# Reordering of the attention projection units in the mix phase, with a new fill table and symbolic operand waits

A Trainium2 kernel in raw Bass, reviewed for correctness before it was run.

## The reference

~~~python
import jax, jax.numpy as jnp
from jax import lax
import numpy as np
D_MODEL = 1024
BATCH = 1
SEQ = 512
DEPTH = 1
HEAD_DIM = 64
SB_HEADS = 8
DIL_GROUPS = ((128, 1), (512, 4), (2048, 16))
DIL_KV_HEADS = 4
DIL_Q_HEADS = DIL_KV_HEADS * len(DIL_GROUPS)
D_FF = 2816
ROPE_THETA = 10000.0
RMS_EPS = 1e-6
Q_BLOCK = 128
SB_W = SB_HEADS * HEAD_DIM
DQ_W = DIL_Q_HEADS * HEAD_DIM
DKV_W = DIL_KV_HEADS * HEAD_DIM
IN_SIZES = (SB_W, SB_W, SB_W, DQ_W, DKV_W, DKV_W, 2 * D_MODEL)
IN_WIDTH = SB_W * 3 + DQ_W + 2 * DKV_W + 2 * D_MODEL
kernel_name = "hybrid_stickbreak_dilated_macaron"
def rmsnorm(x, g):
    xf = x.astype(jnp.float32)
    y = xf * lax.rsqrt(jnp.mean(xf * xf, axis=-1, keepdims=True) + RMS_EPS)
    return (y * g.astype(jnp.float32)).astype(x.dtype)
def swiglu(h, w1, w3, w2):
    return (jax.nn.silu(h @ w1) * (h @ w3)) @ w2
def split_heads(t, n):
    b, s, _ = t.shape
    return t.reshape(b, s, n, HEAD_DIM).transpose(0, 2, 1, 3)
def merge_heads(t):
    b, h, s, dh = t.shape
    return t.transpose(0, 2, 1, 3).reshape(b, s, h * dh)
def rope(t):
    s, dh = t.shape[2], t.shape[3]
    half = dh // 2
    inv_freq = ROPE_THETA ** (-jnp.arange(half, dtype=jnp.float32) / half)
    ang = jnp.arange(s, dtype=jnp.float32)[:, None] * inv_freq[None, :]
    cos, sin = jnp.cos(ang), jnp.sin(ang)
    tf = t.astype(jnp.float32)
    t1, t2 = tf[..., :half], tf[..., half:]
    out = jnp.concatenate([t1 * cos - t2 * sin, t2 * cos + t1 * sin], axis=-1)
    return out.astype(t.dtype)
def stick_breaking_attention(q, k, v):
    s_len = q.shape[2]
    scale = HEAD_DIM ** -0.5
    outs = []
    for i in range(s_len // Q_BLOCK):
        t0, end = i * Q_BLOCK, (i + 1) * Q_BLOCK
        qb, kb, vb = q[:, :, t0:end], k[:, :, :end], v[:, :, :end]
        z = jnp.einsum('bhqd,bhkd->bhqk', qb, kb).astype(jnp.float32) * scale
        t_pos = t0 + jnp.arange(Q_BLOCK)[:, None]
        s_pos = jnp.arange(end)[None, :]
        strict = s_pos < t_pos
        log_not = jnp.where(strict, jax.nn.log_sigmoid(-z), 0.0)
        between = lax.cumsum(log_not, axis=3, reverse=True) - log_not
        a = jnp.where(strict, jnp.exp(jax.nn.log_sigmoid(z) + between), 0.0)
        outs.append(jnp.einsum('bhqk,bhkd->bhqd', a.astype(vb.dtype), vb))
    return jnp.concatenate(outs, axis=2)
def dilated_window_attention(q, k, v):
    b, _, s_len, dh = q.shape
    n_groups = len(DIL_GROUPS)
    nb = s_len // Q_BLOCK
    scale = HEAD_DIM ** -0.5
    qg = q.reshape(b, n_groups, DIL_KV_HEADS, nb, Q_BLOCK, dh).transpose(3, 1, 0, 2, 4, 5)
    def block(args):
        qblk, t0 = args
        t_pos = t0 + jnp.arange(Q_BLOCK)
        outs, lses = [], []
        for g, (window, dil) in enumerate(DIL_GROUPS):
            m = jnp.arange(window // dil + 1)
            idx = t_pos[:, None] - dil * m[None, :]
            valid = idx >= 0
            idx = jnp.maximum(idx, 0)
            kg = jnp.take(k, idx, axis=2)
            vg = jnp.take(v, idx, axis=2)
            sc = jnp.einsum('bhqd,bhqmd->bhqm', qblk[g], kg).astype(jnp.float32) * scale
            sc = jnp.where(valid, sc, -jnp.inf)
            mx = jnp.max(sc, axis=-1, keepdims=True)
            e = jnp.exp(sc - mx)
            den = jnp.sum(e, axis=-1, keepdims=True)
            p = e / den
            outs.append(jnp.einsum('bhqm,bhqmd->bhqd', p.astype(vg.dtype), vg).astype(jnp.float32))
            lses.append(mx + jnp.log(den))
        alpha = jax.nn.softmax(jnp.stack(lses), axis=0)
        return jnp.sum(alpha * jnp.stack(outs), axis=0).astype(v.dtype)
    t0s = jnp.arange(nb, dtype=jnp.int32) * Q_BLOCK
    o = lax.map(block, (qg, t0s))
    return o.transpose(1, 2, 0, 3, 4).reshape(b, DIL_KV_HEADS, s_len, dh)
def setup_inputs(seed: int = 0) -> dict:
    key = jax.random.key(seed)
    ks = jax.random.split(key, 20)
    def w(k, shape, fan_in):
        return jax.random.normal(k, shape, jnp.float32) * fan_in ** -0.5
    def gain(k, shape):
        return 1.0 + 0.05 * jax.random.normal(k, shape, jnp.float32)
    L = DEPTH
    return {
        "x": jax.random.normal(ks[0], (BATCH, SEQ, D_MODEL), jnp.float32),
        "g_ffn1": gain(ks[1], (L, D_MODEL)),
        "w1_a": w(ks[2], (L, D_MODEL, D_FF), D_MODEL),
        "w3_a": w(ks[3], (L, D_MODEL, D_FF), D_MODEL),
        "w2_a": w(ks[4], (L, D_FF, D_MODEL), D_FF),
        "g_mix": gain(ks[5], (L, D_MODEL)),
        "w_in": w(ks[6], (L, D_MODEL, IN_WIDTH), D_MODEL),
        "b_gate": 0.01 * jax.random.normal(ks[7], (L, 2 * D_MODEL), jnp.float32),
        "w_sb_out": w(ks[8], (L, SB_W, D_MODEL), SB_W),
        "w_dil_out": w(ks[9], (L, DKV_W, D_MODEL), DKV_W),
        "w_o": w(ks[10], (L, D_MODEL, D_MODEL), D_MODEL),
        "g_ffn2": gain(ks[11], (L, D_MODEL)),
        "w1_b": w(ks[12], (L, D_MODEL, D_FF), D_MODEL),
        "w3_b": w(ks[13], (L, D_MODEL, D_FF), D_MODEL),
        "w2_b": w(ks[14], (L, D_FF, D_MODEL), D_FF),
        "g_final": gain(ks[15], (D_MODEL,)),
    }
def reference(x, g_ffn1, w1_a, w3_a, w2_a, g_mix, w_in, b_gate, w_sb_out, w_dil_out, w_o,
              g_ffn2, w1_b, w3_b, w2_b, g_final):
    split_points = [int(p) for p in np.cumsum(IN_SIZES)[:-1]]
    for l in range(DEPTH):
        h = rmsnorm(x, g_ffn1[l])
        x = x + 0.5 * swiglu(h, w1_a[l], w3_a[l], w2_a[l])
        h = rmsnorm(x, g_mix[l])
        proj = h @ w_in[l]
        q_sb, k_sb, v_sb, q_dl, k_dl, v_dl, gate_pre = jnp.split(proj, split_points, axis=-1)
        gates = jax.nn.sigmoid(gate_pre + b_gate[l])
        g_sb, g_dl = gates[..., :D_MODEL], gates[..., D_MODEL:]
        y_sb = stick_breaking_attention(split_heads(q_sb, SB_HEADS), split_heads(k_sb, SB_HEADS),
                                        split_heads(v_sb, SB_HEADS))
        y_sb = merge_heads(y_sb) @ w_sb_out[l]
        y_dl = dilated_window_attention(rope(split_heads(q_dl, DIL_Q_HEADS)),
                                        rope(split_heads(k_dl, DIL_KV_HEADS)),
                                        split_heads(v_dl, DIL_KV_HEADS))
        y_dl = merge_heads(y_dl) @ w_dil_out[l]
        x = x + (g_sb * y_sb + g_dl * y_dl) @ w_o[l]
        h = rmsnorm(x, g_ffn2[l])
        x = x + 0.5 * swiglu(h, w1_b[l], w3_b[l], w2_b[l])
    return rmsnorm(x, g_final)
_drawn_inputs = setup_inputs
def setup_inputs(seed=0):
    import zlib
    import numpy as np
    out = dict(_drawn_inputs(seed))
    spreads = {}
    factors = {'b_gate': 31.981, 'g_ffn2': 3.006}
    for name, (base, spread) in spreads.items():
        noise = np.random.default_rng([zlib.crc32(name.encode()), seed]).standard_normal(out[name].shape)
        drawn = base * np.exp(spread * noise) if base else spread * noise
        out[name] = __import__('jax').numpy.asarray(drawn.astype(out[name].dtype))
    for name, factor in factors.items():
        out[name] = (out[name] * factor).astype(out[name].dtype)
    return out
~~~

## The kernel before

This version passed the check below.

Parts that the change does not touch are left out, as marked.

~~~python
from contextlib import ExitStack
import numpy as np
import concourse.bass as bass
from concourse import mybir
P = 128
SEQ = 512
D = 1024
KD = D // P
FF = 2816
NF = FF // P
CHUNKS = ((0, 8), (8, 8), (16, 6))
HD = 64
SB_PAIRS = 4
DL_PAIRS = 2
NG = 3
DIL = 4
BLK = SEQ // P
EPS = 1e-6
NEG = -1e30
RING = 4
FFN_UNITS = 3 * NF + 2
FFN_A = 0
MIX = 2 * NF + len(CHUNKS) * KD
MIX_UNITS = 3 * SB_PAIRS + (NG + 2) * DL_PAIRS
GATE = MIX + MIX_UNITS
END = GATE + KD
WO = END + 3 * KD
FFN_B = WO + KD
UNITS = FFN_B + 2 * NF + len(CHUNKS) * KD
DL_FILL = (2, 1, 2, 1, 2, 1, 2, 2, 1, 2, 1, 2, 1, 2, 1, 2)
START_STEPS = ([("x", 0)] + [("w", (u, 0)) for u in range(RING)] + [("x", k) for k in range(1, KD // 2)]
               + [("w", (0, 1)), ("sq", 0), ("sq", 1)] + [("x", k) for k in range(KD // 2, KD)]
               + [("sq", 2), ("w", (1, 1)), ("sq", 3), ("sq", 4), ("w", (2, 1)), ("sq", 5), ("sq", 6),
                  ("w", (3, 1)), ("sq", 7)])
END_COLS = ((0, 1024), (1024, 512), (1536, 256))
SB_BANKS = (((1, 0), (3, 384)), ((2, 0),), ((0, 0),))
SB_WIDTH = (512, 256, 512)
SB_AT = (0, 512, 768)
def chunk_base(base, c):
    return base + sum(2 * n + KD for _, n in CHUNKS[:c])
def unit_width(u):
    for base in (FFN_A, FFN_B):
        for c, (_, n) in enumerate(CHUNKS):
            at = chunk_base(base, c) + 2 * n
            if at <= u < at + KD:
                return n * P
    if END <= u < WO:
        return END_COLS[(u - END) % 3][1]
    return KD * P
def sb_block(i):
    for b, parts in enumerate(SB_BANKS):
        for blk, col in parts:
            if blk == i:
                return b, col
def mix_schedule():
    s = []
    held = []
    halves = [(half, u) for u in range(MIX, END) for half in ("Ua", "Ub")]
    def fill(n):
        for _ in range(n):
            half, u = halves.pop(0)
            s.append((half, u))
            if half == "Ua" and MIX < u <= GATE:
                s.append(("fin", u - 1))
            if half == "Ub" and u >= GATE:
                held.append(u)
        if ("dpv", 1) in s:
            while held:
                s.append(("gate", held.pop(0)))
    fill(2)
    s.append(("norm", 1))
    fill(4)
    s.append(("scores", 0))
    for h in range(2 * SB_PAIRS):
        wide = h // 2 == SB_PAIRS - 1
        fill(3 if wide else 2)
        if h:
            s.append(("y", h - 1))
        s.append(("suffix", h))
        fill(2 if wide else 1)
        s.append(("scores", h + 1) if h + 1 < 2 * SB_PAIRS else ("dscores", (0, 0)))
        s.append(("pv", h))
    blocks = [(j, r) for j in range(2 * DL_PAIRS) for r in range(DIL)]
    for n, (j, r) in enumerate(blocks):
        fill(DL_FILL[n] - 1)
        if n == 0:
            s.append(("y", 2 * SB_PAIRS - 1))
        if n + 1 < len(blocks):
            s.append(("dscores", blocks[n + 1]))
        s.append(("dadd", (j, r)))
        fill(1)
        if r == 0 and j:
            s.append(("dpv", j - 1))
        s.append(("dturn", (j, r)))
        s.append(("dlo", (j, r)))
        if r == 0 and j:
            s.append(("dy", j - 1))
    s.append(("dpv", 2 * DL_PAIRS - 1))
    fill(len(halves))
    s.append(("dy", 2 * DL_PAIRS - 1))
    return s
MIX_STEPS = mix_schedule()
FINS = [w for kind, w in MIX_STEPS if kind == "fin"]
def mix_kind(u):
    n = u - MIX
    if n < 3 * SB_PAIRS:
        return ("q", "k", "v")[n % 3], n // 3, 0
    n -= 3 * SB_PAIRS
    g = n % (NG + 2)
    return ("rq" if g < NG else ("rk", "rv")[g - NG]), n // (NG + 2), min(g, NG - 1)
ROPES = [u for u in FINS if mix_kind(u)[0] in ("rq", "rk")]
TURNED = [u for u in FINS if mix_kind(u)[0] in ("v", "rv")]
def build(nc, A, out):
    F32, F32R, BF16 = mybir.dt.float32, mybir.dt.float32r, mybir.dt.bfloat16
    ALU, ACT, AX = mybir.AluOpType, mybir.ActivationFunctionType, mybir.AxisListType
    ctx = ExitStack()
    with ctx:
        def sb(name, shape, dt=F32, where=ctx):
            return where.enter_context(nc.sbuf_tensor(name, shape, dt))
        def sem(name):
            return ctx.enter_context(nc.semaphore(name))
        x = sb("x", [P, KD, SEQ])
        xg_hi = sb("xg_hi", [P, KD, SEQ], F32R)
        xg_lo = sb("xg_lo", [P, KD, SEQ], F32R)
        w_raw = sb("w_raw", [P, RING, KD * P])
        w_hi = sb("w_hi", [P, RING, KD * P], F32R)
        w_lo = sb("w_lo", [P, RING, KD * P], F32R)
        rstd = sb("rstd", [P, SEQ])
        gains = sb("gains", [P, 4, KD])
        bias = sb("bias", [P, 2, KD])
        hbias = sb("hbias", [P, 2, KD])
        ones = sb("ones", [P, P])
        cos = sb("cos", [P, SEQ])
        sin = sb("sin", [P, SEQ])
        identf = sb("identf", [P, P])
        tri = sb("tri", [P, P], F32R)
# ... lines 137 to 158 left out
        with ExitStack() as mix:
            ys_hi = sb("ys_hi", [P, SB_PAIRS, SEQ], F32R, mix)
            ys_lo = sb("ys_lo", [P, SB_PAIRS, SEQ], F32R, mix)
            yd_hi = sb("yd_hi", [P, DL_PAIRS, SEQ], F32R, mix)
            yd_lo = sb("yd_lo", [P, DL_PAIRS, SEQ], F32R, mix)
            with ExitStack() as att:
                raw = sb("raw", [P, 2, SEQ], F32, att)
# ... lines 166 to 174 left out
                dq_lo, dk_hi, dk_lo, dv_hi, dv_lo = ([None, None] for _ in range(5))
                def dl_buffers(jp, where):
                    dq_hi[jp] = sb(f"dq_hi{jp}", [P, NG, SEQ], F32R, where)
                    dq_lo[jp] = sb(f"dq_lo{jp}", [P, NG, SEQ], F32R, where)
                    dk_hi[jp] = sb(f"dk_hi{jp}", [P, SEQ], F32R, where)
                    dk_lo[jp] = sb(f"dk_lo{jp}", [P, SEQ], F32R, where)
                    dv_hi[jp] = sb(f"dv_hi{jp}", [P, DIL, P], F32R, where)
                    dv_lo[jp] = sb(f"dv_lo{jp}", [P, DIL, P], F32R, where)
                with ExitStack() as s:
                    sq_hi = sb("sq_hi", [P, 2, SEQ], F32R, s)
# ... lines 185 to 197 left out
        acc = [ctx.enter_context(nc.psum_tensor(f"acc{i}", [P, SEQ], F32)) for i in range(RING)]
        pair_bank = ctx.enter_context(nc.psum_tensor("pair_bank", [P, 2 * SEQ], F32))
        bank = [pair_bank[:, 0:SEQ], pair_bank[:, SEQ:2 * SEQ]]
        bank += [ctx.enter_context(nc.psum_tensor(f"bank{i}", [P, SEQ], F32))[:] for i in (2, 3)]
# ... lines 202 to 232 left out
        op_hi_done = sem("op_hi_done")
        op_lo_done = sem("op_lo_done")
        z_done = sem("z_done")
        soft_step = sem("soft_step")
# ... lines 237 to 261 left out
        N_CONST = 9
        def half_cols(half):
            return slice(half * KD * P // 2, (half + 1) * KD * P // 2)
        def reads(u0, i):
            n = len([u for u in range(u0 % RING, u0, RING) if not MIX <= u < GATE])
            return n + i
        block = ctx.enter_context(nc.Block())
        @block.sync
        def _(sp):
            def load(u0, i, src):
# ... lines 272 to 274 left out
                sp.dma_start(w_raw[:, s, 0:src.shape[-1]], src).then_inc(w_loaded[s], 16)
            def ffn(base, w13, w2, first):
                for c, (f0, n) in enumerate(CHUNKS):
                    u = chunk_base(base, c)
                    i0 = 0
                    if first and c == 0:
                        i0 = 1
                    if i0 == 1:
# ... lines 283 to 303 left out
            ffn(FFN_A, A["w13a"], A["w2a"], True)
            with sp.Fori(0, (MIX_UNITS - 2) // 4) as i:
                for j in range(4):
                    load(MIX + j, i, A["wmix"][4 * i + j])
            for u in range(GATE - 2, GATE):
                load(u, 0, A["wmix"][u - MIX])
            with sp.Fori(0, KD // 4) as i:
                for j in range(4):
# ... lines 312 to 325 left out
        def _(act):
# ... lines 327 to 339 left out
            def up_pair(base, fbase, c, i, tail, n_norm=None):
                for j in (0, 1):
# ... lines 342 to 345 left out
                    for v in ahead:
                        split_hi(v, i, unit_width(v) if tail else KD * P)
                    if n_norm is not None and j == 0:
                        rms(n_norm)
                        act.preload_act_table_set("silu_and_others")
# ... lines 351 to 354 left out
            def ffn(base, fb, n_norm, n_next):
                for c, (f0, n) in enumerate(CHUNKS):
                    u = chunk_base(base, c)
                    lastpair = 1 if c == len(CHUNKS) - 1 else 0
                    lo = 1 if c == 0 else 0
                    if lo:
# ... lines 361 to 367 left out
                    for m in range(KD):
                        if u + m + 2 < UNITS:
                            split_hi(u + m + 2, 0, unit_width(u + m + 2))
                        if c == len(CHUNKS) - 1:
                            if m == 0:
                                act.preload_act_table_set("sqrt_and_others")
# ... lines 374 to 390 left out
            for kind, w in MIX_STEPS:
# ... lines 392 to 399 left out
                    act.activation(gsb[:, w - GATE, :], gsb[:, w - GATE, :], ACT.Tanh, scale=0.5,
                                   bias=hbias[:, 0, w - GATE:w - GATE + 1]).then_inc(gate_done, 1)
                elif kind == "fin":
                    what, pair, g = mix_kind(w)
                    n = w - MIX
                    if what in "qk":
                        act.wait_ge(raw_done, n + 1)
                        dst = (sq_hi if what == "q" else sk_hi)[:, pair % 2, :]
                        src = raw[:, w % 2, :]
                    elif what in ("rq", "rk"):
                        act.wait_ge(rope_step, 2 * (ROPES.index(w) + 1))
                        dst = dq_hi[pair][:, g, :] if what == "rq" else dk_hi[pair][:]
                        src = roped[:]
                    else:
                        act.wait_ge(turned, TURNED.index(w) + 1)
                        if what == "v":
                            dst = sv_hi[:, pair % 2, :, :]
                            src = acc[w % RING][:].rearrange("p (b c) -> p b c", b=BLK)
                        else:
                            dst = dv_hi[pair][:]
                            src = acc[w % RING][:].rearrange("p (b c) -> p b c", b=DIL)
                    if what == "q" or what == "k":
                        if pair >= 2 and what == "q":
                            act.wait_ge(z_done, 3 * (2 * pair - 2))
                    if what == "v" and pair >= 2:
                        act.wait_ge(pv_done, 2 * pair - 2)
                    if what == "rq" and g == 0 and pair == 1:
                        act.wait_ge(pv_done, 2 * SB_PAIRS)
                    act.activation(dst, src, ACT.Copy).then_inc(op_hi_done, 1)
                elif kind == "scores":
                    for b in range(3):
                        t = 3 * w + b
                        e = ebuf[:, SB_AT[b]:SB_AT[b] + SB_WIDTH[b]]
                        act.wait_ge(z_done, t + 1)
                        if w:
                            act.wait_ge(a_split, 3 * (w - 1) + b + 1)
                        act.activation(e, bank[b][:, 0:SB_WIDTH[b]], ACT.Abs).then_inc(soft_step, 1)
                        act.wait_ge(soft_step, 3 * t + 1)
                        act.activation(e, e, ACT.Exp, scale=-1.0).then_inc(soft_step, 1)
                        act.wait_ge(soft_step, 3 * t + 2)
                        act.activation(e, e, ACT.Ln, bias=1.0).then_inc(soft_step, 1)
                elif kind == "suffix":
                    if w == 2 * SB_PAIRS - 1:
                        act.preload_act_table_set("exp_and_others")
                    for b in range(3):
                        act.wait_ge(suffix_done, 3 * w + b + 1)
                        act.activation(ebuf[:, SB_AT[b]:SB_AT[b] + SB_WIDTH[b]], bank[b][:, 0:SB_WIDTH[b]],
                                       ACT.Exp).then_inc(a_done, 1)
                elif kind == "y":
                    rows = slice(HD * (w % 2), HD * (w % 2) + HD)
                    act.wait_ge(pv_done, w + 1)
                    act.activation(ys_hi[rows, w // 2, :], bank[3][rows, :], ACT.Copy).then_inc(ys_hi_done, 1)
                elif kind == "dscores":
# ... lines 453 to 456 left out
                    if n == 0:
                        act.wait_ge(pv_done, 2 * SB_PAIRS)
                    act.activation(prob[:, n % 2, :], pair_bank[:, 0:6 * P], ACT.Exp,
                                   bias=stats[:, n % 2, 1:2], scale=HD ** -0.5,
                                   accum_out=stats[:, n % 2, 2:3]).then_inc(p_done, 1)
                elif kind == "dturn":
                    j, r = w
                    n = DIL * j + r
                    act.wait_ge(pt_turned, n + 1)
                    if r == 0 and j:
                        act.wait_ge(dpv_done, j)
                    act.activation(pT_hi[:, :, r * P:(r + 1) * P], bank[2].rearrange("p (b c) -> p b c", b=DIL),
# ... lines 469 to 487 left out
            for m in range(KD):
# ... lines 489 to 492 left out
                square(m, 2)
            ffn(FFN_B, NF, 2, 3)
            act.wait_ge(mean_done, 4)
            act.activation(col[:], col[:], ACT.Sqrt).then_inc(rms_done, 1)
        @block.vector
        def _(dve):
# ... lines 499 to 523 left out
            def up_pair(base, fbase, c, i, tail, n_norm=None):
                for j in (0, 1):
# ... lines 526 to 529 left out
                    for v in ahead:
                        split_lo(v, i, unit_width(v) if tail else KD * P)
                    if n_norm is not None and j == 0:
                        norm(n_norm)
                    for t, dst in ((0, gate), (1, up)):
# ... lines 535 to 543 left out
            def update_x(u, m, scale):
                s = u % RING
                dve.wait_ge(unit_done, u + 1)
                dve.scalar_tensor_tensor(x[:, m, :], acc[s][:], scale, x[:, m, :], ALU.mult,
                                         ALU.add).then_inc(acc_read[s], 1)
                return s, reads(u, 0)
            def ffn(base, fb, n_norm, n_next):
                for c, (f0, n) in enumerate(CHUNKS):
                    u = chunk_base(base, c)
                    lastpair = 1 if c == len(CHUNKS) - 1 else 0
                    lo = 1 if c == 0 else 0
                    if lo:
# ... lines 556 to 562 left out
                    for m in range(KD):
                        if u + m + 2 < UNITS:
                            split_lo(u + m + 2, 0, unit_width(u + m + 2))
                        s, before = update_x(u + m, m, 0.5)
                        if c == len(CHUNKS) - 1:
                            if n_next < 3:
                                dve.wait_ge(acc_read[s], before + 1)
# ... lines 570 to 572 left out
            def take_out(w):
                what, pair, g = mix_kind(w)
                if w - 2 >= MIX:
                    dve.wait_ge(op_lo_done, w - 2 - MIX + 1)
                dve.wait_ge(unit_done, w + 1)
                if what == "q":
                    dve.scalar_tensor_tensor(raw[:, w % 2, :], acc[w % RING][:], HD ** -0.5, rstd[:], ALU.mult,
                                             ALU.mult).then_inc(raw_done, 1)
                elif what == "rv":
                    dve.tensor_tensor(raw[:, w % 2, :].rearrange("c (r p) -> c p r", r=DIL),
                                      acc[w % RING][:].rearrange("c (p r) -> c p r", r=DIL),
# ... lines 584 to 606 left out
            for kind, w in MIX_STEPS:
                if kind == "Ua":
                    split_lo(w + 2, 0, unit_width(w + 2))
                elif kind == "norm":
                    norm(w)
                    take_out(MIX)
                elif kind == "gate":
                    dve.wait_ge(unit_done, w + 1)
# ... lines 615 to 617 left out
                elif kind == "Ub":
                    if MIX < w < GATE:
                        take_out(w)
                elif kind == "fin":
                    what, pair, g = mix_kind(w)
                    n = w - MIX
                    fin = n + 1
                    src = raw[:, w % 2, :]
                    if what in "qk":
                        hi, lo = (sq_hi, sq_lo) if what == "q" else (sk_hi, sk_lo)
                        dve.wait_ge(op_hi_done, fin)
                        dve.tensor_tensor(lo[:, pair % 2, :], src, hi[:, pair % 2, :].bitcast(F32),
                                          ALU.subtract).then_inc(op_lo_done, 1)
                    elif what in ("rq", "rk"):
                        t = ROPES.index(w)
                        if t:
                            dve.wait_ge(op_lo_done, n)
                        dve.wait_ge(raw_done, fin)
                        dve.tensor_tensor(rope1[:], src, cos[:], ALU.mult).then_inc(rope_step, 1)
                        dve.wait_ge(rope_step, 2 * t + 1)
                        dve.wait_ge(rotated, 4 * (t + 1))
                        dve.tensor_tensor(roped[:].rearrange("c (r p) -> c p r", r=DIL),
                                          rope1[:].rearrange("c (p r) -> c p r", r=DIL),
                                          rope2[:].rearrange("c (p r) -> c p r", r=DIL),
                                          ALU.add).then_inc(rope_step, 1)
                        hi = dq_hi[pair][:, g, :] if what == "rq" else dk_hi[pair][:]
                        lo = dq_lo[pair][:, g, :] if what == "rq" else dk_lo[pair][:]
                        dve.wait_ge(rope_step, 2 * t + 2)
                        dve.wait_ge(op_hi_done, fin)
                        dve.tensor_tensor(lo, roped[:], hi.bitcast(F32), ALU.subtract).then_inc(op_lo_done, 1)
                    elif what == "v":
                        dve.wait_ge(op_hi_done, fin)
                        dve.tensor_tensor(sv_lo[:, pair % 2, :, :],
                                          acc[w % RING][:].rearrange("p (b c) -> p b c", b=BLK),
                                          sv_hi[:, pair % 2, :, :].bitcast(F32), ALU.subtract).then_inc(op_lo_done, 1)
                    else:
                        dve.wait_ge(op_hi_done, fin)
                        dve.tensor_tensor(dv_lo[pair][:], acc[w % RING][:].rearrange("p (b c) -> p b c", b=DIL),
                                          dv_hi[pair][:].bitcast(F32), ALU.subtract).then_inc(op_lo_done, 1)
                elif kind == "scores":
                    for b in range(3):
# ... lines 659 to 661 left out
                        dve.scalar_tensor_tensor(ebuf[:, cols], bank[b][:, 0:SB_WIDTH[b]], 0.0, ebuf[:, cols],
                                                 ALU.max, ALU.add).then_inc(sp_step, 1)
                        dve.wait_ge(sp_step, 2 * t + 1)
                        if w:
# ... lines 666 to 685 left out
                elif kind == "dscores":
# ... lines 687 to 689 left out
                    dve.wait_ge(ds_done, n + 1)
                    dve.tensor_reduce(t[:, 0:1], pair_bank[:, 0:6 * P], AX.X, ALU.max).then_inc(max_step, 1)
                    dve.wait_ge(max_step, 2 * n + 1)
                    dve.tensor_scalar(t[:, 1:2], t[:, 0:1], -HD ** -0.5, None, ALU.mult).then_inc(max_step, 1)
# ... lines 694 to 707 left out
                elif kind == "dlo":
                    j, r = w
                    n = DIL * j + r
                    if r == 0 and j:
                        dve.wait_ge(dpv_done, j)
                    dve.wait_ge(pt_hi_done, n + 1)
# ... lines 714 to 746 left out
            for m in range(KD):
# ... lines 748 to 751 left out
                add_square(m, 2)
            ffn(FFN_B, NF, 2, 3)
            dve.wait_ge(sumsq_done, 4)
            dve.tensor_scalar(col[:], bank[2][:, 0:BLK], 1.0 / D, EPS, ALU.mult, ALU.add).then_inc(mean_done, 1)
# ... lines 756 to 766 left out
        def _(pool):
            pool.wait_ge(const_loaded, 16 * N_CONST)
            half = HD // 2
            for t, w in enumerate(ROPES):
                pool.wait_ge(raw_done, w - MIX + 1)
                if t:
                    pool.wait_ge(rope_step, 2 * t)
# ... lines 774 to 778 left out
        def _(pe):
            def product(o, w_h, w_l, r_h, r_l, first, last, check=False):
                pe.matmul(o, w_h, r_h, start=first, stop=False, skip_group_check=check)
                pe.matmul(o, w_h, r_l, start=False, stop=False, skip_group_check=check)
                return pe.matmul(o, w_l, r_h, start=False, stop=last, skip_group_check=check)
            def bank_free(u0, i):
                last = u0 - RING
                if last < 0 and isinstance(i, int):
                    return
                if not MIX <= last < GATE:
                    pe.wait_ge(acc_read[u0 % RING], reads(u0, i))
                    return
                kind = mix_kind(last)[0]
                if kind in ("q", "k", "rq", "rk"):
                    pe.wait_ge(raw_done, last - MIX + 1)
                else:
                    pe.wait_ge(op_lo_done, last - MIX + 1)
            def unit(u0, i, rhs, ks, before=None, half=None):
                s = u0 % RING
                n = len(ks)
                lo, hi = {None: (0, n), 0: (0, n // 2), 1: (n // 2, n)}[half]
                if half != 1 or u0 < RING:
# ... lines 801 to 843 left out
                    ks = list(range(n))
                    for m in range(4):
                        unit(u + m, 0, hid, ks, (lambda k: pe.wait_ge(hid_lo_done, fb + f0 + k + 1)) if m == 0 else None)
                    for m in range(4, 8):
                        unit(u + m, 0, hid, ks)
            pe.wait_ge(consts_made, 1)
            ffn(FFN_A, 0, 0)
            for kind, w in MIX_STEPS:
                if kind == "Ua":
                    unit(w, 0, xg, K8, (lambda k: pe.wait_ge(xg_lo_done, KD + k + 1)) if w == MIX else None, half=0)
                elif kind == "Ub":
                    unit(w, 0, xg, K8, (lambda k: pe.wait_ge(xg_lo_done, KD + k + 1)) if w == MIX else None, half=1)
                elif kind == "norm":
                    norm(w)
                elif kind == "fin":
                    what, pair, g = mix_kind(w)
                    if what not in ("v", "rv"):
                        continue
                    pe.wait_ge(raw_done, w - MIX + 1)
                    for b in range(BLK):
                        mm = pe.transpose(acc[w % RING][:, b * P:(b + 1) * P], raw[:, w % 2, b * P:(b + 1) * P],
                                          identf[:])
                    mm.then_inc(turned, 1)
                elif kind == "scores":
                    hp, a = w // 2, w % 2
                    rows = slice(HD * a, HD * a + HD)
                    pe.wait_ge(op_lo_done, 3 * hp + 2)
                    if w == 0:
                        pe.wait_ge(mean_done, 2)
                        pe.wait_ge(consts_made, 3)
                        pe.wait_ge(const_loaded, 16 * N_CONST)
                    for b, parts in enumerate(SB_BANKS):
                        if w:
                            pe.wait_ge(a_done, 3 * (w - 1) + b + 1)
                        for n, (i, col) in enumerate(parts):
                            o = bank[b][:, col:col + SEQ - P * i]
                            ks = slice(P * i, P * i + P)
                            product(o, sk_hi[rows, hp % 2, ks], sk_lo[rows, hp % 2, ks],
                                    sq_hi[rows, hp % 2, P * i:SEQ], sq_lo[rows, hp % 2, P * i:SEQ],
                                    n == 0, False, True)
                        for i, col in parts:
                            mm = pe.matmul(bank[b][:, col:col + P], identb[:], mask_sb[:], start=False, stop=False,
                                           skip_group_check=True)
                        mm.then_inc(z_done, 1)
                elif kind == "suffix":
                    for b, parts in enumerate(SB_BANKS):
                        need = (2, 2, 3)[b]
                        pe.wait_ge(sp_split, 3 * w + need)
                        for i, col in parts:
                            for j in range(i, BLK):
                                bj, cj = sb_block(j)
                                at = slice(SB_AT[bj] + cj, SB_AT[bj] + cj + SEQ - P * j)
                                o = bank[b][:, col + P * (j - i):col + SEQ - P * i]
                                m = tri if i == j else negones
                                pe.matmul(o, m[:], spA_hi[:, at], start=False, stop=False, skip_group_check=True)
                                mm = pe.matmul(o, m[:], spA_lo[:, at], start=False, stop=True, skip_group_check=True)
                        mm.then_inc(suffix_done, 1)
                elif kind == "pv":
                    hp = w // 2
                    pe.wait_ge(op_lo_done, 3 * hp + 3)
                    pe.wait_ge(a_split, 3 * w + 3)
                    if w:
                        pe.wait_ge(ys_done, w)
                    for i in range(BLK):
                        b, col = sb_block(i)
                        at = slice(SB_AT[b] + col, SB_AT[b] + col + SEQ - P * i)
                        mm = product(bank[3][:, P * i:SEQ], sv_hi[:, hp % 2, i, :], sv_lo[:, hp % 2, i, :],
                                     spA_hi[:, at], spA_lo[:, at], i == 0, i == BLK - 1, True)
                    mm.then_inc(pv_done, 1)
                elif kind == "dscores":
                    j, r = w
                    jp, n = j // 2, DIL * j + r
                    rows = slice(HD * (j % 2), HD * (j % 2) + HD)
                    own = slice(r * P, (r + 1) * P)
                    pe.wait_ge(op_lo_done, 3 * SB_PAIRS + (NG + 2) * jp + NG + 1)
                    if n:
                        pe.wait_ge(p_done, n)
                    else:
                        pe.wait_ge(a_done, 6 * SB_PAIRS)
                    product(bank[0], dq_hi[jp][rows, 0, own], dq_lo[jp][rows, 0, own], dk_hi[jp][rows, :],
                            dk_lo[jp][rows, :], True, False, True)
                    for g in (1, 2):
                        product(bank[1][:, (g - 1) * P:g * P], dq_hi[jp][rows, g, own], dq_lo[jp][rows, g, own],
                                dk_hi[jp][rows, own], dk_lo[jp][rows, own], g == 1, False, True)
                    pe.matmul(bank[0], identb[:], mask_g0[:, r, :], start=False, stop=True, skip_group_check=True)
                    pe.matmul(bank[1][:, 0:2 * P], identb[:], mask_g12[:], start=False, stop=True,
                              skip_group_check=True).then_inc(ds_done, 1)
                elif kind == "dturn":
                    j, r = w
                    n = DIL * j + r
                    pe.wait_ge(p_step, 4 * n + 4)
                    if n:
                        pe.wait_ge(pt_split, n)
                    for b in range(DIL):
                        mm = pe.transpose(bank[2][:, b * P:(b + 1) * P], prob[:, n % 2, b * P:(b + 1) * P], identf[:])
                    mm.then_inc(pt_turned, 1)
                elif kind == "dpv":
                    jp = w // 2
                    pe.wait_ge(op_lo_done, 3 * SB_PAIRS + (NG + 2) * (jp + 1))
                    pe.wait_ge(pt_split, DIL * (w + 1))
                    if w:
                        pe.wait_ge(yd_done, w)
                    else:
                        pe.wait_ge(ys_done, 2 * SB_PAIRS)
                    for b in range(DIL):
                        mm = product(bank[3], dv_hi[jp][:, b, :], dv_lo[jp][:, b, :],
                                     pT_hi[:, b, :], pT_lo[:, b, :], b == 0, b == DIL - 1)
                    mm.then_inc(dpv_done, 1)
            ys = lambda k: (ys_hi[:, k, :], ys_lo[:, k, :])
            yd = lambda k: (yd_hi[:, k, :], yd_lo[:, k, :])
            with pe.Fori(0, KD // 4) as i:
                for j in range(0, 12, 3):
                    unit(END + j, 3 * i, xg, K8)
                    if j == 0:
                        pe.wait_ge(ys_done, 2 * SB_PAIRS)
                        pe.wait_ge(yd_done, 2 * DL_PAIRS)
                    unit(END + j + 1, 3 * i, ys, K8[0:SB_PAIRS])
                    unit(END + j + 2, 3 * i, yd, K8[0:DL_PAIRS])
            for m in range(KD):
                unit(WO + m, 0, lambda k: (mg_hi[:, k, :], mg_lo[:, k, :]), K8,
                     (lambda k: pe.wait_ge(mg_lo_done, k + 1)) if m == 0 else None)
            ffn(FFN_B, NF, 2)
            for part_sum, sm, count in ((ssum[:], sum_done, 3 * (KD - 1) + KD - 2), (sq[:, (KD - 1) % 2, :], sq_done, 4 * KD)):
                pe.wait_ge(sm, count)
                for b in range(BLK):
                    last = sm is sq_done and b == BLK - 1
                    mm = pe.matmul(bank[2][:, b:b + 1], part_sum[:, b * P:(b + 1) * P], ones[:, 0:1],
                                   start=sm is sum_done and b == 0, stop=last, skip_group_check=True)
            mm.then_inc(sumsq_done, 1)
            for b in range(BLK):
# ... lines 974 to 977 left out
def constants():
# ... lines 979 to 986 left out
    ok0 = (t - s >= 0) & (t - s <= P)
    back = i[:, None] - i[None, :]
    ok12 = np.concatenate([back >= 0, (back >= 0) & (back % 4 == 0)], 1)
    def bf16_bits(v):
        return (np.asarray(v, np.float32).view(np.uint32) >> 16).astype(np.uint16)
    return {
        "cos": np.cos(ang.astype(np.float64)).astype(np.float32)[row],
        "sin": np.sin(ang.astype(np.float64)).astype(np.float32)[row] * sign.astype(np.float32),
        "identf": np.eye(P, dtype=np.float32),
        "trif": -(i[:, None] >= i[None, :]).astype(np.float32),
        "identb": bf16_bits(np.eye(P)),
        "mask_sb": bf16_bits(np.where(i[:, None] < i[None, :], 0.0, NEG)),
        "mask_g0": bf16_bits(np.where(ok0, 0.0, NEG)).reshape(P, DIL, SEQ),
        "mask_g12": bf16_bits(np.where(ok12, 0.0, NEG)),
    }
def kernel(**inputs):
    import concourse.bacc as bacc
    from concourse.bass_utils import run_bass_kernel_spmd
    a = {k: np.asarray(v) for k, v in inputs.items()}
    def units(w):
        k, m = w.shape
        return w.reshape(k // P, P, m // P, P).transpose(2, 1, 0, 3).reshape(m // P, P, k)
    def pairs(w1, w3):
        return np.stack([units(w1), units(w3)], 1).reshape(2 * NF, P, D)
    win = units(a["w_in"][0])
    SBT, DQT = SB_PAIRS, NG * DL_PAIRS
    order = []
    for hp in range(SB_PAIRS):
        order += [hp, SBT + hp, 2 * SBT + hp]
    dq, dk = 3 * SBT, 3 * SBT + DQT
    for jp in range(DL_PAIRS):
        order += [dq + DL_PAIRS * g + jp for g in range(NG)] + [dk + jp, dk + DL_PAIRS + jp]
    gate0 = dk + 2 * DL_PAIRS
    wend = np.concatenate([win[gate0 + KD:gate0 + 2 * KD], units(a["w_sb_out"][0]),
                           units(a["w_dil_out"][0])], 2)
    cols = lambda v: v.reshape(-1, P).T
    arrays = {
        "xT": a["x"][0].T.reshape(KD, P, SEQ).transpose(1, 0, 2),
        "gains": np.stack([cols(a[n].reshape(-1)) for n in ("g_ffn1", "g_mix", "g_ffn2", "g_final")], 1),
        "bias": cols(a["b_gate"][0]).reshape(P, 2, KD),
        "w13a": pairs(a["w1_a"][0], a["w3_a"][0]), "w2a": units(a["w2_a"][0]),
        "w13b": pairs(a["w1_b"][0], a["w3_b"][0]), "w2b": units(a["w2_b"][0]),
        "wmix": win[order], "wgate": win[gate0:gate0 + KD], "wend": wend, "wo": units(a["w_o"][0]),
    }
    arrays.update(constants())
    arrays = {k: np.ascontiguousarray(v) for k, v in arrays.items()}
    nc = bacc.Bacc("TRN2", target_bir_lowering=False, num_devices=1)
    A = {n: nc.dram_tensor("in_" + n, v.shape, mybir.dt.from_np(v.dtype), kind="ExternalInput").ap()
         for n, v in arrays.items()}
    out = nc.dram_tensor("out", (P, KD, SEQ), mybir.dt.float32, kind="ExternalOutput").ap()
    build(nc, A, out)
    r = run_bass_kernel_spmd(nc, [{"in_" + n: v for n, v in arrays.items()}], core_ids=[0])
    y = r.results[0]["out"]
    return np.ascontiguousarray(y.transpose(1, 0, 2).reshape(1, D, SEQ).transpose(0, 2, 1))
~~~

## The change

The mix phase projects 22 units for the stick-breaking and dilated heads. This version replaces the fixed order (all stick-breaking pairs, then the dilated pairs) with an explicit `MIX_ORDER` that spreads the first dilated pair's rotary units among the stick-breaking ones. A per-head table `SB_FILL` sets how many half-units of projection work run beside each head. PE's operand waits on `op_lo_done` now come from a helper, `through`, which looks up a unit's place in the order, and the host permutes the weight columns from the same list.

~~~diff
--- before.py
+++ after.py
@@ -17,17 +17,21 @@
 BLK = SEQ // P
 EPS = 1e-6
 NEG = -1e30
 RING = 4
-FFN_UNITS = 3 * NF + 2
+MIX_ORDER = ([("q", 0, 0), ("k", 0, 0), ("v", 0, 0), ("q", 1, 0), ("k", 1, 0), ("v", 1, 0), ("rk", 0, 0),
+              ("q", 2, 0), ("k", 2, 0), ("v", 2, 0), ("rq", 0, 0), ("rq", 0, 1), ("q", 3, 0), ("k", 3, 0),
+              ("rq", 0, 2), ("v", 3, 0), ("rv", 0, 0)]
+             + [("rk", 1, 0)] + [("rq", 1, g) for g in range(NG)] + [("rv", 1, 0)])
 FFN_A = 0
 MIX = 2 * NF + len(CHUNKS) * KD
-MIX_UNITS = 3 * SB_PAIRS + (NG + 2) * DL_PAIRS
+MIX_UNITS = len(MIX_ORDER)
 GATE = MIX + MIX_UNITS
 END = GATE + KD
 WO = END + 3 * KD
 FFN_B = WO + KD
 UNITS = FFN_B + 2 * NF + len(CHUNKS) * KD
+SB_FILL = ((2, 1), (2, 1), (3, 2), (3, 2), (3, 1), (3, 1), (1, 1), (1, 1))
 DL_FILL = (2, 1, 2, 1, 2, 1, 2, 2, 1, 2, 1, 2, 1, 2, 1, 2)
 START_STEPS = ([("x", 0)] + [("w", (u, 0)) for u in range(RING)] + [("x", k) for k in range(1, KD // 2)]
                + [("w", (0, 1)), ("sq", 0), ("sq", 1)] + [("x", k) for k in range(KD // 2, KD)]
                + [("sq", 2), ("w", (1, 1)), ("sq", 3), ("sq", 4), ("w", (2, 1)), ("sq", 5), ("sq", 6),
@@ -71,14 +75,13 @@
     s.append(("norm", 1))
     fill(4)
     s.append(("scores", 0))
     for h in range(2 * SB_PAIRS):
-        wide = h // 2 == SB_PAIRS - 1
-        fill(3 if wide else 2)
+        fill(SB_FILL[h][0])
         if h:
             s.append(("y", h - 1))
         s.append(("suffix", h))
-        fill(2 if wide else 1)
+        fill(SB_FILL[h][1])
         s.append(("scores", h + 1) if h + 1 < 2 * SB_PAIRS else ("dscores", (0, 0)))
         s.append(("pv", h))
     blocks = [(j, r) for j in range(2 * DL_PAIRS) for r in range(DIL)]
     for n, (j, r) in enumerate(blocks):
@@ -101,14 +104,11 @@
     return s
 MIX_STEPS = mix_schedule()
 FINS = [w for kind, w in MIX_STEPS if kind == "fin"]
 def mix_kind(u):
-    n = u - MIX
-    if n < 3 * SB_PAIRS:
-        return ("q", "k", "v")[n % 3], n // 3, 0
-    n -= 3 * SB_PAIRS
-    g = n % (NG + 2)
-    return ("rq" if g < NG else ("rk", "rv")[g - NG]), n // (NG + 2), min(g, NG - 1)
+    return MIX_ORDER[u - MIX]
+def through(*units):
+    return max(MIX_ORDER.index(u) for u in units) + 1
 ROPES = [u for u in FINS if mix_kind(u)[0] in ("rq", "rk")]
 TURNED = [u for u in FINS if mix_kind(u)[0] in ("v", "rv")]
 def build(nc, A, out):
     F32, F32R, BF16 = mybir.dt.float32, mybir.dt.float32r, mybir.dt.bfloat16
@@ -422,9 +422,9 @@
                         if pair >= 2 and what == "q":
                             act.wait_ge(z_done, 3 * (2 * pair - 2))
                     if what == "v" and pair >= 2:
                         act.wait_ge(pv_done, 2 * pair - 2)
-                    if what == "rq" and g == 0 and pair == 1:
+                    if n == through(("rv", 0, 0)):
                         act.wait_ge(pv_done, 2 * SB_PAIRS)
                     act.activation(dst, src, ACT.Copy).then_inc(op_hi_done, 1)
                 elif kind == "scores":
                     for b in range(3):
@@ -866,9 +866,9 @@
                     mm.then_inc(turned, 1)
                 elif kind == "scores":
                     hp, a = w // 2, w % 2
                     rows = slice(HD * a, HD * a + HD)
-                    pe.wait_ge(op_lo_done, 3 * hp + 2)
+                    pe.wait_ge(op_lo_done, through(("q", hp, 0), ("k", hp, 0)))
                     if w == 0:
                         pe.wait_ge(mean_done, 2)
                         pe.wait_ge(consts_made, 3)
                         pe.wait_ge(const_loaded, 16 * N_CONST)
@@ -899,9 +899,9 @@
                                 mm = pe.matmul(o, m[:], spA_lo[:, at], start=False, stop=True, skip_group_check=True)
                         mm.then_inc(suffix_done, 1)
                 elif kind == "pv":
                     hp = w // 2
-                    pe.wait_ge(op_lo_done, 3 * hp + 3)
+                    pe.wait_ge(op_lo_done, through(("v", hp, 0)))
                     pe.wait_ge(a_split, 3 * w + 3)
                     if w:
                         pe.wait_ge(ys_done, w)
                     for i in range(BLK):
@@ -914,9 +914,9 @@
                     j, r = w
                     jp, n = j // 2, DIL * j + r
                     rows = slice(HD * (j % 2), HD * (j % 2) + HD)
                     own = slice(r * P, (r + 1) * P)
-                    pe.wait_ge(op_lo_done, 3 * SB_PAIRS + (NG + 2) * jp + NG + 1)
+                    pe.wait_ge(op_lo_done, through(("rq", jp, NG - 1), ("rk", jp, 0)))
                     if n:
                         pe.wait_ge(p_done, n)
                     else:
                         pe.wait_ge(a_done, 6 * SB_PAIRS)
@@ -938,9 +938,9 @@
                         mm = pe.transpose(bank[2][:, b * P:(b + 1) * P], prob[:, n % 2, b * P:(b + 1) * P], identf[:])
                     mm.then_inc(pt_turned, 1)
                 elif kind == "dpv":
                     jp = w // 2
-                    pe.wait_ge(op_lo_done, 3 * SB_PAIRS + (NG + 2) * (jp + 1))
+                    pe.wait_ge(op_lo_done, through(("rv", jp, 0)))
                     pe.wait_ge(pt_split, DIL * (w + 1))
                     if w:
                         pe.wait_ge(yd_done, w)
                     else:
@@ -1009,15 +1009,11 @@
     def pairs(w1, w3):
         return np.stack([units(w1), units(w3)], 1).reshape(2 * NF, P, D)
     win = units(a["w_in"][0])
     SBT, DQT = SB_PAIRS, NG * DL_PAIRS
-    order = []
-    for hp in range(SB_PAIRS):
-        order += [hp, SBT + hp, 2 * SBT + hp]
-    dq, dk = 3 * SBT, 3 * SBT + DQT
-    for jp in range(DL_PAIRS):
-        order += [dq + DL_PAIRS * g + jp for g in range(NG)] + [dk + jp, dk + DL_PAIRS + jp]
-    gate0 = dk + 2 * DL_PAIRS
+    first = {"q": 0, "k": SBT, "v": 2 * SBT, "rq": 3 * SBT, "rk": 3 * SBT + DQT, "rv": 3 * SBT + DQT + DL_PAIRS}
+    order = [first[what] + DL_PAIRS * g + pair for what, pair, g in MIX_ORDER]
+    gate0 = first["rv"] + DL_PAIRS
     wend = np.concatenate([win[gate0 + KD:gate0 + 2 * KD], units(a["w_sb_out"][0]),
                            units(a["w_dil_out"][0])], 2)
     cols = lambda v: v.reshape(-1, P).T
     arrays = {
~~~

## The check

The check is the build for the chip, then a run in the instruction-level simulator with its race detector on. The run must end, and the outputs must be finite and agree with the reference within bounds. The ways it can end:

A. it passes
B. a data race: two accesses to the same memory (SBUF, PSUM or DRAM) that nothing orders, a PSUM bank conflict among them
C. a semaphore race: a wait that different increments can meet, or an increment or clear that is not ordered with a wait and can change what the wait sees
D. deadlock or hang: instructions wait on each other for ever, whether the build finds the cycle, the simulator stops, or the run times out
E. NaN or inf turns up in an output or on the way
F. wrong values: finite, but they differ from the reference by more than the check allows
G. a read of memory that was never written or still holds another tile's data, or an access out of bounds
H. the build refuses the kernel: no space, an operand or instruction that the hardware rules do not allow, or a check of the builder such as low-precision accumulation
I. the chip stops the program with an error

## The review, before the run

**Host layout and indices.** `first` gives rq at 12, rk at 18, rv at 20 and `gate0` at 22, as before. `MIX_UNITS` is still 22, so the weight loads and the ring positions do not move. rk and rv now carry g = 0 instead of 2, and no code shown reads g for them except the host formula, where 0 is right. Safe.

**`raw` ring.** `take_out(w)` waits for `op_lo_done` of unit w-2. That increment follows every reader of the slot: ACT's copy, PE's transposes, Pool's rotation and DVE itself. Each fin adds one in list order, so `through` = index + 1 is the right count. Safe.

**`acc` ring.** `bank_free` asks `mix_kind(last)` and waits on `raw_done` or `op_lo_done`. It follows the new order. Safe.

**Rope buffers.** `ROPES` and `TURNED` are derived from `FINS`. DVE waits `op_lo_done` ≥ n before it rewrites `rope1` and `roped`. Pool waits `rope_step` ≥ 2t before it rewrites `rope2`. Rope now starts at unit 6, after `scores` 0, whose PE side waited for `const_loaded`. Safe.

**Reuse of sq/sk/sv.**
- q2 waits z_done ≥ 6 and q3 waits z_done ≥ 12, both from earlier scores.
- v2 waits pv_done ≥ 2, from pv 0 and pv 1.
- The second dilated pair's wait sits at n == 17 (rk of pair 1), the first unit of that pair in the list. Safe.

**Schedule against waits.** This deserves the least trust, because PE runs `MIX_STEPS` strictly in order. `fill` emits `("fin", u - 1)` only after `("Ua", u)`. Unit k is therefore finished only once half number 2(k+1)+1 has been popped.

Six halves are popped before `scores` 0. With `SB_FILL`, the halves popped when each step is reached are:

| step | halves popped | unit needed | halves required |
|---|---|---|---|
| pv 0 | 9 | v0 = 2 | 7 |
| scores 2 | 12 | k1 = 4 | 11 |
| pv 2 | 17 | v1 = 5 | 13 |
| scores 4 | 22 | k2 = 8 | 19 |
| pv 4 | 26 | v2 = 9 | 21 |
| scores 6 | 30 | k3 = 13 | 29 |
| **pv 6** | **32** | **v3 = 15** | **33** |
| dscores (0,0) | 34 | rq(0,2) = 14 | 31 |

pv 6 comes one half too early. Head 6 has fill (1, 1). The first emits Ua of unit 15 and fin 14. The second emits Ub of unit 15. Then come `scores` 7 and `("pv", 6)`. Ua of unit 16, which brings fin 15, is popped by head 7's first fill.

At pv 6, PE executes `pe.wait_ge(op_lo_done, through(("v", hp, 0)))` with hp = 3, a wait for 16. Fins 0 to 14 give only 15.

The sixteenth increment is DVE's subtract for v3, which waits `op_hi_done` ≥ 16. ACT's copy for v3 waits `turned` ≥ 4. The fourth `turned` increment comes from PE's transposes in fin 15, which stand after pv 6 in PE's own stream. PE has made three: v0, v1 and v2.

PE thus waits for DVE, DVE for ACT, and ACT for an instruction that PE has yet to reach. No other visible instruction increments `op_lo_done` or `turned`. The old order had v3 at index 11, needing 25 halves against 29 popped, so it had slack.

**Other failures.** Nothing before pv 6 looks unordered or unwritten. The arithmetic is the same and only the order moves. `FFN_UNITS` is removed, and no shown line uses it.

The repair is to pop one more half before pv 6, for example (1, 2) for head 6 and (1, 0) for head 7, or to move v3 one place earlier.

Chances: A 3%, B 2%, C 1%, D 91%, E 0.5%, F 1%, G 0.5%, H 1%, I 0%.

Forecast: D

## The result

The version deadlocked.

~~~text
DeadlockException: Deadlock detected!
simulate(): machine quiescent with 8 timeline(s) still parked — deadlock:
  core 0 I-1419: parked on SemWait { wait: SyncWait { sync_type: semaphore, id: 144, ant_name: Some("turned"), wait_mode: sem_ge_imm, wait_value: Some(4), wait_reg: None }, receive_overhead_ns: 4 }
  core 0 I-3030: parked on SemWait { wait: SyncWait { sync_type: semaphore, id: 157, ant_name: Some("pv_done"), wait_mode: sem_ge_imm, wait_value: Some(7), wait_reg: None }, receive_overhead_ns: 7 }
  core 0 I-3032: parked on DeviceAcquire { device: Engine { engine: DVE, component: WAIT_STAGE }, role: OTHER, parts: DeviceParts { mask: 65535, mode: 0 } }
  core 0 I-3034: parked on DeviceAcquire { device: Engine { engine: DVE, component: WAIT_STAGE }, role: OTHER, parts: DeviceParts { mask: 65535, mode: 0 } }
  core 0 I-3036: parked on DeviceAcquire { device: Engine { engine: DVE, component: WAIT_STAGE }, role: OTHER, parts: DeviceParts { mask: 65535, mode: 0 } }
  core 0 I-4186: parked on SemWait { wait: SyncWait { sync_type: semaphore, id: 143, ant_name: Some("raw_done"), wait_mode: sem_ge_imm, wait_value: Some(18), wait_reg: None }, receive_overhead_ns: 8 }
  core 0 I-6156: parked on SemWait { wait: SyncWait { sync_type: semaphore, id: 148, ant_name: Some("op_lo_done"), wait_mode: sem_ge_imm, wait_value: Some(16), wait_reg: None }, receive_overhead_ns: 12 }
  core 0 I-8536: parked on SemWait { wait: SyncWait { sync_type: semaphore, id: 120, ant_name: Some("wlo_done"), wait_mode: sem_ge_reg, wait_value: None, wait_reg: Some("SP_tmp_329") }, receive_overhead_ns: 0 }
  Core 0: DVE waits for PE, PE waits for DVE.
  The program has branches, so an instruction said to be still to come may never run.
  Core 0: DVE is stuck at I-3030 (TensorCopy, kernel.py:667): pv_done (Sem157) is 6 and must be >= 7. PE I-6168 (Matmult, kernel.py:783) would add 1, but comes 12 instructions after I-6156, where PE is stuck; 1 more instruction would add to it.
  Core 0: PE is stuck at I-6156 (EventSemaphore, just before kernel.py:781): op_lo_done (Sem148) is 15 and must be >= 16. DVE I-3051 (TensorTensor, kernel.py:650) would add 1, but comes 12 instructions after I-3030, where DVE is stuck; 6 more instructions would add to it.
  Core 0: PL is stuck at I-4186 (EventSemaphore, just before kernel.py:776): raw_done (Sem143) is 16 and must be >= 18. DVE I-3071 (TensorTensor, kernel.py:582) would add 1, but comes 24 instructions after I-3030, where DVE is stuck; 5 more instructions would add to it.
[cut]
~~~

## The repair

A later version passed the same check. Against the failing version:

~~~diff
--- before.py
+++ after.py
@@ -24,20 +24,20 @@
              + [("rk", 1, 0)] + [("rq", 1, g) for g in range(NG)] + [("rv", 1, 0)])
 FFN_A = 0
 MIX = 2 * NF + len(CHUNKS) * KD
 MIX_UNITS = len(MIX_ORDER)
 GATE = MIX + MIX_UNITS
 END = GATE + KD
 WO = END + 3 * KD
 FFN_B = WO + KD
 UNITS = FFN_B + 2 * NF + len(CHUNKS) * KD
-SB_FILL = ((2, 1), (2, 1), (3, 2), (3, 2), (3, 1), (3, 1), (1, 1), (1, 1))
-DL_FILL = (2, 1, 2, 1, 2, 1, 2, 2, 1, 2, 1, 2, 1, 2, 1, 2)
+SB_FILL = ((2, 1), (2, 1), (3, 1), (3, 2), (3, 1), (3, 1), (2, 2), (1, 1))
+DL_FILL = (1, 1, 2, 1, 2, 1, 2, 2, 1, 2, 1, 2, 1, 2, 1, 2)
 START_STEPS = ([("x", 0)] + [("w", (u, 0)) for u in range(RING)] + [("x", k) for k in range(1, KD // 2)]
                + [("w", (0, 1)), ("sq", 0), ("sq", 1)] + [("x", k) for k in range(KD // 2, KD)]
                + [("sq", 2), ("w", (1, 1)), ("sq", 3), ("sq", 4), ("w", (2, 1)), ("sq", 5), ("sq", 6),
                   ("w", (3, 1)), ("sq", 7)])
 END_COLS = ((0, 1024), (1024, 512), (1536, 256))
 SB_BANKS = (((1, 0), (3, 384)), ((2, 0),), ((0, 0),))
 SB_WIDTH = (512, 256, 512)
 SB_AT = (0, 512, 768)
 def chunk_base(base, c):
~~~

## Why

The fault is the last but one pair of `SB_FILL`, read against the place of `("v", 3, 0)` in `MIX_ORDER`.

`fill` emits `("fin", u - 1)` just after `("Ua", u)`, so unit k (counted from `MIX`) is finished at half number 2(k+1)+1. Unit v3 has index 15, so `fin` 15 comes with half 33. Six halves are popped before `scores` 0. Heads 0 to 6 of the failing `SB_FILL` add 3+3+5+5+4+4+2 = 26. The step `("pv", 6)` is thus emitted at 32 halves, one short.

Around that point the step list reads: `scores` 7, `pv` 6, Ua of unit 16, `fin` 15, `y` 6. PE, ACT and DVE each walk this list in order.

PE finishes `scores` 7 and reaches `pv` 6. There `pe.wait_ge(op_lo_done, through(("v", hp, 0)))` asks for 16, but fins 0 to 14 give 15. That is I-6156, and I-6168 lies 12 instructions later, which fits the four blocks of three matmuls in `pv`.

The sixteenth increment is DVE's subtract in `fin` 15, I-3051, with "6 more instructions" to come, as 22 units require. DVE has not reached it. It is parked at I-3030 (kernel.py:667) on `pv_done` ≥ 7. By the line numbers this falls in the `scores` branch, in lines left out, and `pv_done` 7 is `pv` 6. So DVE holds the increment after a wait on PE, and PE holds `pv_done` after a wait on DVE.

A second chain closes by itself. I-1419 is parked on `turned` ≥ 4, which fits ACT's copy for v3. PE's transposes for it are in `fin` 15, behind `pv` 6. Pool follows: its next rope unit has index 17, and `raw_done` is 16 of 18.

In the repair, head 6 goes from (1, 1) to (2, 2). The counts become 9, 12, 16, 21, 25, 29, 33 after heads 0 to 6. Half 33 is Ua of unit 16, so `fin` 15 now stands before `scores` 7 and `pv` 6 for PE, ACT and DVE alike. This is a cure: the producer is moved ahead of the wait, and the wait is unchanged.

Head 2, from (3, 2) to (3, 1), and `DL_FILL[0]`, from 2 to 1, break no cycle; the first even takes back one half. They balance the budget. There are 30 units and so 60 halves. The failing tables use 6 + 28 + 25 = 59 and leave one for `fill(len(halves))`; the repaired tables use 6 + 29 + 24 = 59. Head 6 at (2, 2) alone would need 61, and `halves.pop(0)` would fail on an empty list (not run). At the first `dadd` the count is 35 in both versions, and the counts agree from there on.

One extra half for head 6, as (1, 2) or (2, 1), uses 60 and would suffice by the same count (not run).

The repair leaves no spare half at two steps: `scores` 6 has 29 of 29 and `pv` 6 has 33 of 33. What buffer the wait at line 667 protects is not shown.

## On a chip

It would hang on a chip too: the waits and increments are in the program, PE's matmuls and the instructions of ACT and DVE run in program order, and no timing can supply the missing increment. The Trainium skill, "Debugging Trainium Hangs", names an unsatisfiable set of semaphore waits as a cause of kernel hangs; no chip run is shown.

## The review in hindsight

The review was right in letter and cause. What decided it was turning `("fin", u - 1)` after `("Ua", u)` into a number, half 2(k+1)+1, and setting that against the running sum of `SB_FILL` for the steps in its table, which wait on `op_lo_done`. Only the `pv` 6 row failed, 32 against 33, and the tool's `op_lo_done` 15 of 16 is that row.

Its loop, PE to DVE to ACT to PE through `turned`, is real, and I-1419 is parked on `turned` ≥ 4. The tool reports a shorter one: DVE never arrived at `fin` 15, because it stopped earlier on `pv_done` ≥ 7. That wait is in lines left out of the `scores` branch, so the review could not have read it.

Of its suggested repairs, (1, 2) with (1, 0) keeps the total of halves at 59 and brings 33 before `pv` 6; moving v3 one place earlier needs 31 of the 32 popped. Both are sound by count and not run.

## What to carry to other kernels

When a fixed step list drives several in-order engines and the order of producers changes, compute for each wait the position at which its producer is emitted and compare it with the position of the waiter. Do it for the last heads as well as the first: here every step had enough halves except one, which was short by one. A wait computed correctly from the new order, as `through` does, says nothing about whether the producer precedes it in the step list. Check as well the waits that stand ahead of the producer in its own engine's stream: here DVE waits for `pv` 6 inside `scores` 7, so `fin` 15 has to precede `scores` 7 too. When the fill counts are changed, also check their sum against the supply.
